# A change to a kernel

A Trainium2 kernel in raw Bass. Each change is traced through the code before it is run; then its result is given, and at the end why.

## The inputs

From the reference program:

~~~python
D_MODEL = 1024
BATCH = 1
SEQ = 512
DEPTH = 1
SSM_EXPAND = 2
D_INNER = SSM_EXPAND * D_MODEL
SSM_HEAD_DIM = 64
SSM_HEADS = D_INNER // SSM_HEAD_DIM
SSM_GROUPS = 8
SSM_HPG = SSM_HEADS // SSM_GROUPS
SSM_STATE = 128
SSM_CONV = 4
SSM_CHUNK = 128
SSM_XBC = D_INNER + 2 * SSM_GROUPS * SSM_STATE
ATT_HEAD_DIM = 64
ATT_HEADS = D_MODEL // ATT_HEAD_DIM
ATT_KV_GROUPS = 4
ATT_HPG = ATT_HEADS // ATT_KV_GROUPS
D_ATT = ATT_HEADS * ATT_HEAD_DIM
CMP_LEN = 32
CMP_STRIDE = 16
CMP_HIDDEN = 256
SEL_BLOCK = 64
SEL_TOPK = 16
WINDOW = 512
Q_BLOCK = 128
ROPE_THETA = 500000.0
ROPE_DIM = ATT_HEAD_DIM // 4
MLP_HIDDEN = 4 * D_MODEL
NORM_EPS = 1e-6
NEG = -1e30
BIG = 1e30
SPLIT_SIZES = (D_INNER, SSM_XBC, SSM_HEADS, D_ATT, 6 * ATT_KV_GROUPS * ATT_HEAD_DIM, 3 * ATT_HEADS, 2 * D_MODEL)
SPLIT_POINTS = tuple(int(v) for v in np.cumsum(SPLIT_SIZES)[:-1])
IN_COLS = sum(SPLIT_SIZES)
kernel_name = 'hybrid_ssd_nsa_gated_block'
~~~

The reference program's inputs, by name, type and shape:

~~~text
x: float32 [1, 512, 1024]
positions: int32 [1, 512]
g_norm_mix: float32 [1, 1024]
w_in: float32 [1, 1024, 10832]
conv_w: float32 [1, 4, 4096]
conv_b: float32 [1, 4096]
dt_bias: float32 [1, 32]
a_log: float32 [1, 32]
d_skip: float32 [1, 32]
g_ssm_norm: float32 [1, 2048]
w_ssm_branch: float32 [1, 2048, 1024]
cmp_pe_k: float32 [1, 32, 64]
cmp_pe_v: float32 [1, 32, 64]
w_cmp_k1: float32 [1, 2048, 256]
w_cmp_k2: float32 [1, 256, 64]
w_cmp_v1: float32 [1, 2048, 256]
w_cmp_v2: float32 [1, 256, 64]
w_attn_branch: float32 [1, 1024, 1024]
w_o: float32 [1, 1024, 1024]
g_norm_mlp: float32 [1, 1024]
w_up: float32 [1, 1024, 4096]
w_down: float32 [1, 4096, 1024]
g_norm_final: float32 [1024]
~~~

## The kernel

This version passes the check below. Parts that the changes do not touch are left out, as marked.

~~~python
from contextlib import ExitStack
import numpy as np
import concourse.bass as bass
from concourse import mybir
F32 = mybir.dt.float32
F32R = mybir.dt.float32r
BF16 = mybir.dt.bfloat16
I32 = mybir.dt.int32
ALU = mybir.AluOpType
ACT = mybir.ActivationFunctionType
AX = mybir.AxisListType
P = 128
S = 512
D = 1024
KT = D // P
NC = S // P
D_INNER = 2048
HEADS = 32
GROUPS = 8
HPG = HEADS // GROUPS
N_STATE = 128
XBC = D_INNER + 2 * GROUPS * N_STATE
CONV = 4
HD = 64
A_HEADS = 16
KVG = 4
R = A_HEADS // KVG
CMP = (S - 32) // 16 + 1
CMP_HID = 256
HIDDEN = 4 * D
EPS = 1e-6
NEG = -1e30
C_Z = 0
C_XS = D_INNER
C_B = C_XS + D_INNER
C_C = C_B + GROUPS * N_STATE
C_DT = C_XS + XBC
C_Q = C_DT + HEADS
C_KV = C_Q + A_HEADS * HD
C_AG = C_KV + 6 * KVG * HD
C_MIX = C_AG + 3 * A_HEADS
U_SMALL = 0
U_KV = 2
U_Q = U_KV + 12
U_SSM = U_Q + 8
U_MIX = U_SSM + 6 * GROUPS
U_WO = U_MIX + 40
U_MLP = U_WO + 8
UNITS = U_MLP + 64
K_ID, K_TRI, K_STRI, K_PERM, K_CB, K_CM, K_F = 0, 128, 256, 384, 512, 640, 768
K_HALF = 770
K_N = 770 + 128
MAGIC = 12582912.0
TWO_PI = 2 * np.pi
PI_A = 6.28125
PI_B = float(np.float32(np.round((TWO_PI - PI_A) * 2**20) / 2**20))
PI_C = float(TWO_PI - PI_A - PI_B)
SIN_MAX = 3.1415925
# ... lines 59 to 82 left out
    def __init__(self, eng, sem):
        self.eng, self.sem, self.n, self.base = eng, sem, 0, 0
    def __call__(self, ins):
        ins.then_inc(self.sem, 1)
        self.n += 1
    def wait(self):
        self.eng.wait_ge(self.sem, self.base + self.n)
    def loop(self, it, per):
        self.before, self.per = self.n, per
        self.base, self.n = self.before + it * per, 0
    def end(self, rounds):
        assert self.n == self.per, (self.n, self.per)
        self.base, self.n = 0, self.before + rounds * self.per
def build(nc, a, out):
    ctx = ExitStack()
    with ctx:
        sem_names = {}
        def sem(name):
            return ctx.enter_context(nc.semaphore(name))
        at = [16512]
        def sb(name, shape, dt=F32, offset=None):
            size = 4 if dt in (F32, F32R, I32) else 2
            nbytes = (int(np.prod(shape[1:])) * size + 31) // 32 * 32
            where = at[0] if offset is None else offset
            if offset is None:
                at[0] += nbytes
            assert where + nbytes <= 229344, (name, where + nbytes)
            return nc.alloc_sbuf_tensor_at(name, list(shape), dt, offset=where)
# ... lines 111 to 130 left out
        whi = [sb(f"whi{i}", [P, KT * P], F32R) for i in range(2)]
        wlo = [sb(f"wlo{i}", [P, KT * P], F32R) for i in range(2)]
# ... lines 133 to 148 left out
        at[0] = region
# ... lines 150 to 155 left out
        at[0] = region + 2 * 4 * NC * D + 4 * D + 8 * 4 * S + 3 * 4 * S
# ... lines 157 to 169 left out
        at[0] = region + 2 * 4 * NC * D
# ... lines 171 to 178 left out
        at[0] = hid_at
# ... lines 180 to 186 left out
        at[0] = kcx_at
# ... lines 188 to 190 left out
        at[0] = region + 2 * 4 * NC * D + 4 * D + 8 * 4 * S + 3 * 4 * S
# ... lines 192 to 201 left out
        at[0] = region
# ... lines 203 to 221 left out
        at[0] = after_y
# ... lines 223 to 227 left out
        at[0] = region
# ... lines 229 to 233 left out
        at[0] = after_y
# ... lines 235 to 237 left out
        at[0] = mix_end
        gfin = sb("gfin", [P, D])
        stat2 = sb("stat2", [P, 2, 24])
        V_CW, V_CB, V_GMIX, V_GSSM, V_GMLP, V_PE, V_D = 0, 128, 160, 168, 184, 192, 224
        bank = [ctx.enter_context(nc.psum_tensor(f"bank{i}", [P, 512], F32)) for i in range(8)]
        raw_loaded = [sem(f"raw_loaded{i}") for i in range(2)]
        whi_ready = sem("whi_ready")
# ... lines 245 to 348 left out
        yn_ready = sem("yn_ready")
# ... lines 350 to 380 left out
        def columns(weight, row0, col, width=P):
            return weight[row0:row0 + D, bass.ds(col, width)].rearrange("(k p) n -> p k n", p=P)
        def h_bank(k):
            return bank[(0, 1, 3, 4, 5, 6, 7, 2)[k]]
        def h2_bank(k):
            return bank[(2, 3, 0, 1, 4, 5, 6, 7)[k]]
        PAIRS = 2 * NC * KVG * 2
        def pair(n):
            return n // 32, n // 8 % 4, n // 2 % 4, n % 2
        def width(n):
            return (pair(n)[1] + 1) * P
        def narrow(n):
            return width(n) <= 256
# ... lines 394 to 411 left out
        def cmp_pair(c):
            return 8 * c - 2 if c else 1
# ... lines 414 to 430 left out
        def turned_bank(k):
            return bank[4 + k % 2]
        WO_ORDER = (0, 1, 2, 3)
        DOWN_ORDER = (2, 3, 0, 1)
        def wait_sum(eng, n, sums, done):
            if n < NC - 1:
                eng.wait_ge(sum_done, sums + (n + 1))
            else:
                eng.wait_ge(unit_done, done)
        block = ctx.enter_context(nc.Block())
        @block.sync
        def _(sp):
# ... lines 443 to 460 left out
            sp.dma_start(pos_i[:], a["positions"].to_broadcast([P, S])).then_inc(small_loaded, 16)
            def load(u, slot, source):
                if not (isinstance(u, int) and u < 2):
                    sp.wait_ge(wlo_ready, u - 1)
                dst = raw[slot][:].rearrange("p (k n) -> p k n", k=source.shape[1])
                sp.dma_start(dst, source).then_inc(raw_loaded[slot], 16)
            load(0, 0, columns(w_in, 0, C_DT))
            load(1, 1, columns(w_in, 0, C_AG))
# ... lines 469 to 498 left out
            def rows(weight, row, half):
                return weight[bass.ds(row, 2 * P), half * 512:(half + 1) * 512].rearrange("(k p) n -> p k n", p=P)
# ... lines 501 to 516 left out
        def loaded(u):
            return 16 * (u // 2 + 1)
        KV_LANDED = loaded(U_Q - 1)
        SSM_LANDED = KV_LANDED + 128 + 16
        MIX_LANDED = SSM_LANDED + 16 * 3 * GROUPS
        WO_LANDED = MIX_LANDED + 16 * 20
        MLP_LANDED = WO_LANDED + 16 * 4
        Z_READ = U_Q // 2 + 1
        @block.gpsimd
        def _(pool):
            nc.gpsimd.memset(ones[:], 1.0).then_inc(ones_set, 1)
            nc.gpsimd.memset(mean_ssm[:], GROUPS / D_INNER).then_inc(ones_set, 1)
            nc.gpsimd.memset(eps_col[:], EPS).then_inc(ones_set, 1)
            def low(slot):
                nc.gpsimd.tensor_tensor(wlo[slot][:], raw[slot][:], whi[slot][:].bitcast(F32),
                                        ALU.subtract).then_inc(wlo_ready, 1)
            with pool.Fori(0, U_SSM // 2 + 1) as two:
                for slot in range(2):
                    pool.wait_ge(whi_ready, two * 2 + (slot + 1))
                    low(slot)
            for n in range(PAIRS):
# ... lines 538 to 545 left out
            with pool.Fori(U_SSM // 2 + 1, UNITS // 2) as two:
                for slot in range(2):
                    pool.wait_ge(whi_ready, two * 2 + (slot + 1))
                    low(slot)
        @block.scalar
        def _(act):
            def split(u, slot, landed):
                act.wait_ge(raw_loaded[slot], landed)
                if not (isinstance(u, int) and u < 2):
                    act.wait_ge(unit_done, u - 1)
                nc.scalar.activation(whi[slot][:], raw[slot][:], ACT.Copy).then_inc(whi_ready, 1)
            act.wait_ge(ones_set, 3)
            nc.scalar.activation(stat[:, 4:5], eps_col[:, 0:1], ACT.Sqrt)
# ... lines 559 to 627 left out
            def high_q(u):
                act.wait_ge(q_ready, u + 1)
                for e in range(2):
                    rows = slice(e * HD, (e + 1) * HD)
                    nc.scalar.activation(q_hl[rows, 2 * u + e, :], vtmp[rows, u % 2, :], ACT.Copy).then_inc(qhi_ready, 1)
            for u in range(8):
                act.wait_ge(unit_done, U_Q + u + 1)
                act.wait_ge(raw_loaded[u % 2], KV_LANDED + 32 * (u // 2 + 2) if u < 6 else KV_LANDED + 128 + 16)
                nc.scalar.activation(whi[u % 2][:], raw[u % 2][:], ACT.Copy).then_inc(whi_ready, 1)
                if u >= 4:
                    act.wait_ge(cs_ready, u // 2 - 1)
# ... lines 639 to 643 left out
            def cmp_exp(c):
                act.wait_ge(cs_centred, c + 1)
                nc.scalar.activation(cp[:, 1], cp[:, 0], ACT.Exp).then_inc(cs_exp, 1)
            def exp(n, r2):
                at_step = 2 * n + r2
                act.wait_ge(max_ready, scored[n][r2])
                if at_step == 4:
                    act.wait_ge(qlo_ready, 16)
                if at_step >= 6:
                    act.wait_ge(prob_turned, turn_no[n - 3][r2 if not narrow(n - 3) else 0] + 1)
                b, off = score_place[n][r2]
                nc.scalar.activation(prob[at_step % 6][:, 0:width(n)], bank[b][:, off:off + width(n)], ACT.Exp,
                                     bias=nmax[:, at_step % 8:at_step % 8 + 1],
                                     accum_out=esum[:, at_step % 8:at_step % 8 + 1]).then_inc(exp_ready, 1)
            def high_out(a):
                rr, i, g, _ = pair(2 * a)
                act.wait_ge(o_done, a + 1)
                nc.scalar.activation(o_hi[:, rr + 2 * g, i * P:(i + 1) * P],
                                     bank[6 + a % 2][:, 0:P], ACT.Copy).then_inc(ohi_ready, 1)
            def copy_cmp(c):
                act.wait_ge(prob_turned, cmp_no[c] + 1)
                if c >= NC:
                    act.wait_ge(o_done, 4 * (c - NC) + 4)
                nc.scalar.activation(pcT[c % NC][:].rearrange("p t k -> p (t k)"),
                                     turned_bank(cmp_no[c])[:, 0:256], ACT.Copy).then_inc(pT_act, 1)
            def copy_turned(n):
                rr = pair(n)[0]
                if narrow(n):
                    if n % 2:
                        return
                    to = pT[rr][:, 2 * (n % 2):2 * (n % 2) + 2, 0:width(n)]
                else:
                    to = pT[rr][:, 2 * (n % 2), 0:width(n)]
                act.wait_ge(prob_turned, turn_no[n][0] + 1)
                if n >= 2:
# ... lines 679 to 682 left out
                else:
                    src = src[:, 0:width(n)]
                nc.scalar.activation(to, src, ACT.Copy).then_inc(pT_act, 1)
            for m in ahead[0]:
                for r2 in range(2):
                    exp(m, r2)
            cmp_exp(0)
            for n in range(PAIRS):
                for m in ahead[n + 1]:
                    if not narrow(m):
                        exp(m, 0)
                        exp(m, 1)
# ... lines 695 to 706 left out
            high_out(PAIRS // 2 - 1)
            def split_next(landed, done, slot):
                act.wait_ge(unit_done, done)
                act.wait_ge(raw_loaded[slot], landed)
                nc.scalar.activation(whi[slot][:], raw[slot][:], ACT.Copy).then_inc(whi_ready, 1)
            def norm_root(g, sums=2):
                act.wait_ge(yms_done, g + 1)
                nc.scalar.activation(rs, bank[sums][:], ACT.Ln, bias=eps_col[:, 0:1]).then_inc(yln_ready, 1)
                act.wait_ge(yln_ready, g + 1)
                nc.scalar.activation(rs, rs, ACT.Exp, scale=-0.5).then_inc(yrs_ready, 1)
            def high_y(g):
                for j in range(2):
                    act.wait_ge(yn_ready, g * 2 + (j + 1))
                    nc.scalar.activation(y_hi[:, bass.ds(g * 2 + j, 1), :], yt[:, j:j + 1, :], ACT.Copy).then_inc(yhi_ready, 1)
            def squares(g):
                for j in range(2):
                    act.wait_ge(y_gated, g * 2 + (j + 1))
                    nc.scalar.activation(sq[:, j, :], yt[:, j, :], ACT.Square).then_inc(ysq_ready, 1)
            def group(g, first):
                def arrive(j):
                    split_next(g * 48 + (SSM_LANDED + 16 * (j // 2 + 1)), g * 6 + (U_SSM + j + 1), j % 2)
                def tile_of(j):
                    return g * 2 + j if j < 2 else g + (16 if j == 2 else 24)
                def conv_first(j):
                    nc.scalar.activation(grp[:, j, :], bank[j % 2][:], ACT.Identity,
                                         scale=vt[:, bass.ds(tile_of(j) + (V_CW + 3 * 32), 1)],
                                         bias=vt[:, bass.ds(tile_of(j) + V_CB, 1)]).then_inc(conv_begun, 1)
                def conv_silu(j):
                    act.wait_ge(conv_summed, g * 4 + (j + 1))
                    nc.scalar.activation(grp[:, j, :], grp[:, j, :], ACT.Silu).then_inc(conv_ready, 1)
                def seg_exp(c):
                    act.wait_ge(seg_summed, g * 4 + (c + 1))
                    nc.scalar.activation(mdec[:, c].rearrange("p h l -> p (h l)"), bank[6 + c % 2][:],
                                         ACT.Exp).then_inc(dec_exp, 1)
                arrive(0)
                if not first:
                    act.wait_ge(ssm_steps, g * 8 - 4)
                conv_first(0)
                if not first:
                    squares(g - 1)
                for j in range(1, 4):
                    arrive(j)
                    conv_first(j)
                    if j == 1 and not first:
                        norm_root(g - 1)
                    seg_exp(j - 1)
                    if j == 1 and not first:
                        high_y(g - 1)
                seg_exp(3)
                for j in range(4):
                    conv_silu(j)
                arrive(4)
                nc.scalar.activation(grp[:, 4, :], bank[0][:], ACT.Silu).then_inc(unit_read[0], 1)
                act.wait_ge(b_turned, g + 1)
                nc.scalar.activation(btok[:].rearrange("p c n -> p (c n)"), bank[4][:], ACT.Copy).then_inc(btok_ready, 1)
                arrive(5)
                nc.scalar.activation(grp[:, 5, :], bank[1][:], ACT.Silu).then_inc(unit_read[1], 1)
                for j in range(2):
                    act.wait_ge(eo_summed, g * 2 + (j + 1))
                    nc.scalar.activation(eo[:, j, :], bank[6 + j][:, P:S], ACT.Exp).then_inc(eo_ready, 1)
            group(0, first=True)
            with act.Fori(1, GROUPS) as g:
                group(g, first=False)
            def mix(m, first):
                for t in range(2):
                    for i in range(5):
                        j = 5 * t + i
                        split_next(m * 80 + (MIX_LANDED + 16 * (j // 2 + 1)), m * 10 + (U_MIX + j + 1), j % 2)
                        if i < 2:
                            nc.scalar.activation(sig[:, i, :], bank[4 * t + i][:], ACT.Sigmoid).then_inc(mix_sig, 1)
                        if first and j == 0:
                            squares(GROUPS - 1)
                        if first and j == 2:
                            norm_root(GROUPS - 1, sums=6)
                            high_y(GROUPS - 1)
                    act.wait_ge(mix_sum, m * 2 + (t + 1))
                    nc.scalar.activation(m_hi[:, bass.ds(m * 2 + t, 1), :], mt[:, 0:1, :], ACT.Copy).then_inc(mhi_ready, 1)
            mix(0, first=True)
            with act.Fori(1, 4) as m:
                mix(m, first=False)
            def square2(i, half, n, c):
                m = NC * half + n
                if m >= 2:
                    act.wait_ge(n2_sumsq[i], m - 1)
                nc.scalar.activation(junk2[:, m % 2, :], x1[:, c, half * 512:half * 512 + 512],
                                     ACT.Square, accum_out=stat2[:, i, 8 * half + c:8 * half + c + 1]).then_inc(n2_sumsq[i], 1)
            def root_table(i):
                nc.scalar.activation(stat2[:, i, 20:21], eps_col[:, 0:1], ACT.Sqrt)
            def second_half(i, order, ready, count, src, sem_to):
                def scale(n):
                    c = order[n]
                    act.wait_ge(n2_rstd[i], n + 1)
                    nc.scalar.activation(xn2[:, c, 0:512], src[:, c, 0:512], ACT.Copy,
                                         scale=stat2[:, i, 12 + c:13 + c]).then_inc(sem_to, 1)
# ... lines 801 to 810 left out
            def split_wo(j):
                split_next(WO_LANDED + 16 * (j // 2 + 1), U_WO + j + 1, j % 2)
# ... lines 813 to 827 left out
                def split_mlp(j):
                    split_next(q * 128 + (MLP_LANDED + 16 * (j // 2 + 1)), q * 16 + (U_MLP + j + 1), j % 2)
# ... lines 830 to 843 left out
            with act.Fori(0, 3) as q:
                quarter(q, last=False)
            quarter(3, last=True)
            act.wait_ge(xg_ready, NC)
            second_half(1, DOWN_ORDER, down_added, 4 + 3 * 2 * NC + NC, xn2, out_first)
        @block.vector
        def _(dve):
            step = Steps(dve, dve_steps)
            V = nc.vector
# ... lines 853 to 917 left out
            def blocks(i):
                if i == 0:
                    V.memset(hid[:], 0.0).then_inc(hid_zeroed, 1)
                    V.memset(kc[:], 0.0).then_inc(hid_zeroed, 1)
                else:
                    dve.wait_ge(hid_summed, 1)
                for jj in range(16):
                    V.tensor_scalar(blk[:, jj, 0:KVG * CMP].rearrange("p (g k) -> p g k", g=KVG),
                                    kcx[:, i, :, 2 * jj:2 * jj + 16 * (CMP - 1) + 1:16],
                                    vt[:, V_PE + 16 * i + jj:V_PE + 16 * i + jj + 1], None,
                                    ALU.add).then_inc(blk_ready, 1)
# ... lines 929 to 997 left out
            def cos_q(u):
                dve.wait_ge(q_copied, u + 1)
                if u >= 2:
                    dve.wait_ge(qlo_ready, 2 * u - 2)
                V.scalar_tensor_tensor(vtmp[:, u % 2, :], bank[u % 2][:], float(HD) ** -0.5, ropeC[:],
                                       ALU.mult, ALU.mult).then_inc(q_cos_ready, 1)
            def rope_q(u):
                dve.wait_ge(q_swapped, u + 1)
                if u:
                    dve.wait_ge(q_ready, u)
                roped = vtmp[:, u % 2, :]
                step(V.tensor_tensor(rtmp[:], bank[6 + u % 2][:], ropeS[:], ALU.mult))
                dve.wait_ge(q_cos_ready, u + 1)
                step.wait()
                V.tensor_tensor(roped, roped, rtmp[:], ALU.add).then_inc(q_ready, 1)
            def low_q(u):
                for e in range(2):
                    rows = slice(e * HD, (e + 1) * HD)
                    dve.wait_ge(qhi_ready, 2 * u + e + 1)
                    V.tensor_tensor(q_hl[(1 - e) * HD:(2 - e) * HD, 2 * u + e, :], vtmp[rows, u % 2, :],
                                    q_hl[rows, 2 * u + e, :].bitcast(F32), ALU.subtract).then_inc(qlo_ready, 1)
            def cmp_read(rr, pp):
                dve.wait_ge(cs_ready, rr * 2 + (pp + 1))
                for e in range(2):
                    V.tensor_tensor(cs[:, rr, e, :, 2 * pp:2 * pp + 2],
                                    bank[4 + pp][:].rearrange("p (i h e k) -> p i h e k", i=NC, e=2, k=32)[:, :, :, e],
                                    cbias[:].unsqueeze(2).to_broadcast([P, NC, 2, 32]),
                                    ALU.add).then_inc(cs_read, 1)
            def cmp_centre(c):
                rr, i = divmod(c, NC)
                if c:
                    dve.wait_ge(prob_turned, cmp_no[c - 1] + 1)
                else:
                    dve.wait_ge(cs_read, 8)
                step(V.tensor_reduce(cst8[:, 3, :].rearrange("p (e h) -> p e h", e=2), cs[:, rr, :, i], AX.X, ALU.max))
                step.wait()
                V.tensor_tensor(cp[:, 0].rearrange("p (e h) k -> p e h k", e=2), cs[:, rr, :, i],
                                cst8[:, 3, :].rearrange("p (e h) -> p e h", e=2).unsqueeze(3).to_broadcast([P, 2, 4, 32]),
                                ALU.subtract).then_inc(cs_centred, 1)
            def cmp_probs(c):
                rr, i = divmod(c, NC)
                dve.wait_ge(cs_exp, c + 1)
                step(V.tensor_reduce(cst8[:, 0, :], cp[:, 1], AX.X, ALU.add))
                step(V.tensor_tensor(cp[:, 0], cp[:, 1], cmask[:, i, :].unsqueeze(1).to_broadcast([P, 8, 32]),
                                     ALU.mult))
                step.wait()
                step(V.reciprocal(cst8[:, 1, :], cst8[:, 0, :]))
                step.wait()
                gates = gate[:, i, 0:16].rearrange("p (m e r) -> p e m r", m=2, e=2)[:, :, :, 2 * rr:2 * rr + 2]
                step(V.tensor_tensor(cst8[:, 2, :].rearrange("p (e m r) -> p e m r", e=2, m=2),
                                     cst8[:, 1, :].rearrange("p (e m r) -> p e m r", e=2, m=2), gates, ALU.mult))
                step.wait()
                V.tensor_tensor(cp[:, 2], cp[:, 0], cst8[:, 2, :].unsqueeze(2).to_broadcast([P, 8, 32]),
                                ALU.mult).then_inc(cp_ready, 1)
# ... lines 1052 to 1064 left out
            def over_sum(n):
                dve.wait_ge(exp_ready, 2 * n + 2)
                if n >= 4:
                    dve.wait_ge(prob_ready, 2 * n - 6)
                at_step = 2 * n % 8
                V.reciprocal(rsum[:, at_step:at_step + 2], esum[:, at_step:at_step + 2]).then_inc(over_sum_ready, 1)
# ... lines 1071 to 1083 left out
            def low_out(a):
                rr, i, g, _ = pair(2 * a)
                dve.wait_ge(ohi_ready, a + 1)
                where = (slice(None), rr + 2 * g, slice(i * P, (i + 1) * P))
                V.tensor_tensor(o_lo[where], bank[6 + a % 2][:, 0:P], o_hi[where].bitcast(F32),
                                ALU.subtract).then_inc(olo_ready, 1)
# ... lines 1090 to 1105 left out
            for n in range(PAIRS):
                for m in ahead[n + 1]:
                    row_max(m)
                if n + 1 < PAIRS:
                    over_sum(n + 1)
                if n == 0:
                    cmp_probs(0)
                copy_turned(n)
                if n % 2 == 1 and n >= 3:
                    low_out((n - 3) // 2)
                if n % 8 == 1 and n < 57:
                    cmp_centre(n // 8 + 1)
                if n % 8 == 3 and n < 59:
                    cmp_probs(n // 8 + 1)
            low_out(PAIRS // 2 - 1)
            def norm_tail(g):
                dve.wait_ge(y_gated, g * 2 + 2)
                dve.wait_ge(yrs_ready, g + 1)
                for j in range(2):
                    V.scalar_tensor_tensor(yt[:, j, :], yt[:, j, :], vt[:, bass.ds(g * 2 + (V_GSSM + j), 1)], rs,
                                           ALU.mult, ALU.mult).then_inc(yn_ready, 1)
                for j in range(2):
                    where = bass.ds(g * 2 + j, 1)
                    dve.wait_ge(yhi_ready, g * 2 + (j + 1))
                    dve.wait_ge(yn_ready, g * 2 + (j + 1))
                    V.tensor_tensor(y_lo[:, where, :], yt[:, j:j + 1, :], y_hi[:, where, :].bitcast(F32),
                                    ALU.subtract).then_inc(ylo_ready, 1)
            steps = Steps(dve, ssm_steps)
            dve.wait_ge(dta_split, 3)
            def gated(g):
                for j in range(2):
                    dve.wait_ge(eo_ready, g * 2 + (j + 1))
                    dve.wait_ge(yo_done, g * 2 + (j + 1))
                    steps(V.tensor_tensor(eo[:, j, :], bank[4 + j][:, P:S], eo[:, j, :], ALU.mult))
                    steps.wait()
                    steps(V.tensor_tensor(yt[:, j, P:S], yt[:, j, P:S], eo[:, j, :], ALU.add))
                    dve.wait_ge(unit_read[j], g + Z_READ)
                    steps.wait()
                    V.tensor_tensor(yt[:, j, :], yt[:, j, :], grp[:, 4 + j, :], ALU.mult).then_inc(y_gated, 1)
            def group(g, first):
                steps.n, steps.base = 0, 0 if first else g * 8 - 4
                heads = bass.ds(g * HPG, HPG)
                def seg_operand(c):
                    if c or not first:
                        dve.wait_ge(seg_summed, g * 4 + c)
                    for part, to in enumerate((seg_hi, seg_lo)):
                        V.tensor_tensor(to[:], tri.unsqueeze(1).to_broadcast([P, HPG, P]),
                                        dta_parts[:, part, c, heads].bitcast(F32).unsqueeze(2).to_broadcast([P, HPG, P]),
                                        ALU.mult).then_inc(segr_ready, 1)
                def conv(j):
                    tile = g * 2 + j if j < 2 else g + (16 if j == 2 else 24)
                    dve.wait_ge(conv_begun, g * 4 + (j + 1))
                    for back in range(1, CONV):
                        ins = V.scalar_tensor_tensor(
                            grp[:, j, back:S], bank[j % 2][:, 0:S - back],
                            vt[:, bass.ds(tile + (V_CW + (CONV - 1 - back) * 32), 1)],
                            grp[:, j, back:S], ALU.mult, ALU.add)
                        if back < CONV - 1:
                            ins.then_inc(conv_step, 1)
                            dve.wait_ge(conv_step, g * 8 + (j * 2 + back))
                        else:
                            ins.then_inc(conv_summed, 1)
                seg_operand(0)
                if not first:
                    gated(g - 1)
                conv(0)
                seg_operand(1)
                conv(1)
                seg_operand(2)
                if not first:
                    norm_tail(g - 1)
                V.tensor_copy(dtab[:].rearrange("p c (h d) -> p c h d", h=HPG),
                              dtT[:, 1, 1:NC, heads].unsqueeze(3).to_broadcast([P, NC - 1, HPG, HD])).then_inc(dtab_ready, 1)
                conv(2)
                seg_operand(3)
                conv(3)
                for n in range(2):
                    dve.wait_ge(x_turned, g * 2 + (n + 1))
                    src = bank[2 + n][:].rearrange("p (c h d) -> p c h d", c=2, h=HPG)
                    V.tensor_tensor(xdt[:, 2 * n:2 * n + 2].rearrange("p c (h d) -> p c h d", h=HPG), src,
                                    dtT[:, 0, 2 * n:2 * n + 2, heads].unsqueeze(3).to_broadcast([P, 2, HPG, HD]),
                                    ALU.mult).then_inc(xdt_ready, 1)
                    w = 2 - n
                    V.tensor_tensor(xdd[:, 2 * n:2 * n + w].rearrange("p c (h d) -> p c h d", h=HPG), src[:, 0:w],
                                    dd[:, 2 * n:2 * n + w, heads].unsqueeze(3).to_broadcast([P, w, HPG, HD]),
                                    ALU.mult).then_inc(xdd_ready, 1)
                dve.wait_ge(cb_done, g + 1)
                V.tensor_tensor(cbm[:], bank[5][:].rearrange("p (c l) -> p c l", c=NC),
                                tri.unsqueeze(1).to_broadcast([P, NC, P]), ALU.mult).then_inc(cbm_ready, 1)
                dve.wait_ge(cbm_ready, g + 1)
                for c in range(NC):
                    dve.wait_ge(dec_exp, g * 4 + (c + 1))
# ... lines 1198 to 1205 left out
                                          decs[:, 1, c, heads].unsqueeze(2).to_broadcast([P, HPG, HD]), ALU.mult))
                    steps.wait()
                    V.tensor_tensor(prev[:, c, :], prev[:, c, :], bank[4 + c // 2][:, (c % 2) * 256:(c % 2) * 256 + 256],
                                    ALU.add).then_inc(prev_ready, 1)
                for j in range(2):
                    dve.wait_ge(yd_done, g * 2 + (j + 1))
                    steps(V.scalar_tensor_tensor(yt[:, j, :], grp[:, j, :], vt[:, bass.ds(g * 2 + (V_D + j), 1)],
                                                 bank[2 + j][:], ALU.mult, ALU.add))
                assert steps.n == (4 if first else 8)
            group(0, first=True)
            with dve.Fori(1, GROUPS) as g:
                group(g, first=False)
            dve.sem_inc(mlo_ready, 2)
            steps.n, steps.base = 0, GROUPS * 8 - 4
            gated(GROUPS - 1)
            norm_tail(GROUPS - 1)
            with dve.Fori(0, 4) as m:
                for t in range(2):
                    dve.wait_ge(mix_sig, m * 4 + (2 * t + 2))
                    dve.wait_ge(mlo_ready, m * 2 + (t + 2))
                    for i, done in ((1, 3), (0, 5)):
                        dve.wait_ge(unit_done, m * 10 + (U_MIX + 5 * t + done))
                        V.tensor_tensor(mt[:, i, :], bank[4 * t + 3 - i][:], sig[:, i, :], ALU.mult).then_inc(mix_part, 1)
                    dve.wait_ge(mix_part, m * 4 + (2 * t + 2))
                    V.tensor_tensor(mt[:, 0, :], mt[:, 0, :], mt[:, 1, :], ALU.add).then_inc(mix_sum, 1)
                    where = bass.ds(m * 2 + t, 1)
                    dve.wait_ge(mhi_ready, m * 2 + (t + 1))
                    V.tensor_tensor(m_lo[:, where, :], mt[:, 0:1, :], m_hi[:, where, :].bitcast(F32),
                                    ALU.subtract).then_inc(mlo_ready, 1)
            dve.sem_inc(down_added, 4)
            dve.wait_ge(x1_loaded, 16)
            def before_roots(i):
                dve.wait_ge(n2_sumsq[i], NC)
                V.tensor_scalar(stat2[:, i, 4:8], stat2[:, i, 0:4], 1.0 / D, EPS, ALU.mult, ALU.add).then_inc(n2_pre[i], 1)
            def one_over(i, n, c):
                dve.wait_ge(n2_rms[i], n + 1)
                V.reciprocal(stat2[:, i, 12 + c:13 + c], stat2[:, i, 16 + c:17 + c]).then_inc(n2_rstd[i], 1)
                dve.wait_ge(n2_rstd[i], n + 1)
                return stat2[:, i, 12 + c:13 + c]
            def normed(n):
                c = WO_ORDER[n]
                V.tensor_scalar(xn2[:, c, 512:D], x1[:, c, 512:D], one_over(0, n, c), None, ALU.mult).then_inc(xn2_ready, 1)
# ... lines 1248 to 1261 left out
            def final(n):
                c = DOWN_ORDER[n]
                V.scalar_tensor_tensor(xn2[:, c, 512:D], x1[:, c, 512:D], one_over(1, n, c), gfin[:, 512:D],
                                       ALU.mult, ALU.mult).then_inc(out_ready, 1)
# ... lines 1266 to 1291 left out
            with dve.Fori(0, 3) as q:
                quarter(q, last=False)
            quarter(3, last=True)
            final(NC - 1)
        @block.tensor
        def _(pe):
            T = nc.tensor
            def unit(u, slot, read=None, landing=None):
                pe.wait_ge(whi_ready, u + 1)
                if read is not None:
                    pe.wait_ge(unit_read[slot], read)
                for k in range(KT):
                    if landing is not None:
                        pe.wait_ge(landing, k + 1)
                    for n, part in enumerate((h_hi, h_lo)):
                        T.matmul(bank[slot][:], whi[slot][:, k * P:(k + 1) * P], part[:, k, :],
                                 start=(k == 0 and n == 0), stop=False)
                pe.wait_ge(wlo_ready, u + 1)
                for k in range(KT):
                    mm = T.matmul(bank[slot][:], wlo[slot][:, k * P:(k + 1) * P], h_hi[:, k, :],
                                  start=False, stop=(k == KT - 1))
                mm.then_inc(unit_done, 1)
            pe.wait_ge(const_loaded, 16)
# ... lines 1315 to 1333 left out
            def swap(src, bank_to, signal):
                T.matmul(bank_to[:], perm, src, start=True, stop=True).then_inc(signal, 1)
            def turn_v(b, pp):
                pe.wait_ge(unit_read[(U_KV + 4 * b + 6 + pp) % 2], (U_KV + 4 * b + 6 + pp) // 2 + 1)
                if b:
                    pe.wait_ge(v_ready, pp + 1)
                elif pp == 0:
                    pe.wait_ge(gate_ready, 1)
                for c in range(NC):
                    mm = T.transpose(bank[4 + pp][:, c * P:(c + 1) * P], vtmp[:, pp, c * P:(c + 1) * P], ident)
                mm.then_inc(v_turned, 1)
            def swap_k(b, pp):
                pe.wait_ge(unit_read[(U_KV + 4 * b + 4 + pp) % 2], (U_KV + 4 * b + 4 + pp) // 2 + 1)
                if b:
                    pe.wait_ge(k_ready, pp + 1)
                swap(kT[:, b, pp, :], bank[6 + pp], k_swapped)
# ... lines 1350 to 1407 left out
            def q_unit(u):
                if u < 2:
                    pe.wait_ge(unit_read[u], U_Q // 2)
                else:
                    pe.wait_ge(q_copied, u - 1)
                    pe.wait_ge(q_cos_ready, u - 1)
                unit(U_Q + u, u % 2)
            def swap_q(u):
                if u >= 2:
                    pe.wait_ge(q_ready, u - 1)
                pe.wait_ge(q_copied, u + 1)
                swap(q_s[:, u % 4, :], bank[6 + u % 2], q_swapped)
            def cmp_scores(rr, pp):
                pe.wait_ge(q_copied, rr * 4 + (2 * pp + 2))
                if rr:
                    pe.wait_ge(cs_read, 2 * pp + 2)
                for i in range(NC):
                    for r2 in range(2):
                        n = (i * 2 + r2) * 64
                        w = min(P, S - n)
                        mm = T.matmul(bank[4 + pp][:, n:n + w], q_s[:, 2 * pp + r2, i * P:(i + 1) * P],
                                      kc[:, pp, 0:w], start=True, stop=True)
                mm.then_inc(cs_ready, 1)
            def scores(n):
# ... lines 1432 to 1434 left out
                for r2 in range(2):
                    u = rr * 4 + 2 * pp + r2
                    b, off = score_place[n][r2]
                    if n < 64 and i == 0 and br == 0:
                        pe.wait_ge(qlo_ready, 2 * u + 2)
                    if r2 == 0 or not narrow(n):
                        if score_free[n][r2]:
                            pe.wait_ge(exp_ready, score_free[n][r2])
                    for part in kk[br]:
                        T.matmul(bank[b][:, off:off + w], q_hl[:, 2 * u + e, i * P:(i + 1) * P], part[:, g, 0:w],
                                 start=(part is kk[br][0] and off == 0), stop=(part is kk[br][1]),
                                 skip_group_check=narrow(n))
                    if not narrow(n):
                        T.matmul(bank[b][:, i * P:(i + 1) * P], ident_bf[:], causal_bf[:],
                                 start=False, stop=True, skip_group_check=True).then_inc(s_ready, 1)
                if narrow(n):
                    T.matmul(bank[b][:, 0:2 * w].rearrange("p (r k) -> p r k", r=2)[:, :, i * P:(i + 1) * P], ident_bf[:],
                             causal_bf[:].unsqueeze(1).to_broadcast([P, 2, P]),
                             start=False, stop=True, skip_group_check=True).then_inc(s_ready, 1)
            def turn_to(k):
                if k >= 2:
                    pe.wait_ge(*copied[k - 2])
                else:
                    pe.wait_ge(cs_read, 8)
                return turned_bank(k)
            def turn_cmp(c):
                pe.wait_ge(cp_ready, c + 1)
                to = turn_to(cmp_no[c])
                for t in range(2):
                    mm = T.transpose(to[:, t * P:(t + 1) * P],
                                     cp[:, 2, 4 * t:4 * t + 4, :].rearrange("p h k -> p (h k)"), ident)
                mm.then_inc(prob_turned, 1)
            def turn(n):
                i = pair(n)[1]
                for r2 in range(2):
                    pe.wait_ge(prob_ready, 2 * n + r2 + 1)
                    if r2 == 0 or not narrow(n):
                        to = turn_to(turn_no[n][r2])
                    off = r2 * width(n) if narrow(n) else 0
                    for t in range(i + 1):
                        mm = T.transpose(to[:, off + t * P:off + (t + 1) * P],
                                         prob[(2 * n + r2) % 6][:, t * P:(t + 1) * P], ident)
                    if r2 or not narrow(n):
                        mm.then_inc(prob_turned, 1)
            def weigh(n):
# ... lines 1480 to 1493 left out
                if br:
# ... lines 1495 to 1497 left out
                    T.matmul(bank[6 + a % 2][:, 0:P], vcd[:, g, :], pcT[i][:, g % 2, :],
                             start=False, stop=True, skip_group_check=True).then_inc(o_done, 1)
            q_unit(0)
            pe.wait_ge(kvc_ready, 6)
# ... lines 1502 to 1523 left out
            def from_state(g):
                pe.wait_ge(prev_ready, g * 3 + 3)
                for j in range(2):
                    for c in range(1, NC):
                        mm = T.matmul(bank[4 + j][:, c * P:(c + 1) * P], prev[:, c - 1, j * P:(j + 1) * P],
                                      grp[:, 3, c * P:(c + 1) * P], start=True, stop=True)
                    mm.then_inc(yo_done, 1)
            def norm_sum(g, sums=2):
                for j in range(2):
                    pe.wait_ge(ysq_ready, g * 2 + (j + 1))
                    mm = T.matmul(bank[sums][:], mean_ssm[:], sq[:, j, :], start=(j == 0), stop=(j == 1))
                mm.then_inc(yms_done, 1)
            def group(g, first):
                def group_unit(j):
                    if j < 2:
                        pe.wait_ge(unit_read[j], g + Z_READ - 1)
                    else:
                        pe.wait_ge(conv_summed, g * 4 + (j - 1))
                    unit(g * 6 + (U_SSM + j), j % 2)
                def seg(c):
                    pe.wait_ge(segr_ready, g * 8 + (2 * c + 2))
                    if c >= 2:
                        pe.wait_ge(dec_exp, g * 4 + (c - 1))
                    elif first:
                        pe.wait_ge(olo_ready, PAIRS // 2)
                    else:
                        pe.wait_ge(eo_ready, g * 2 - 1 + c)
                    for part in (seg_hi, seg_lo):
                        mm = T.matmul(bank[6 + c % 2][:], stri_r[:], part[:].rearrange("p h l -> p (h l)"),
                                      start=(part is seg_hi), stop=(part is seg_lo))
                    mm.then_inc(seg_summed, 1)
                group_unit(0)
                if not first:
                    from_state(g - 1)
                seg(0)
                for j in range(1, 4):
                    group_unit(j)
                    if j == 1 and not first:
                        norm_sum(g - 1)
                    seg(j)
                group_unit(4)
                if not first:
                    pe.wait_ge(yrs_ready, g)
                pe.wait_ge(conv_ready, g * 4 + 2)
                for n in range(2):
                    for c in range(2 * n, 2 * n + 2):
                        for j in range(2):
                            mm = T.transpose(bank[2 + n][:, (c % 2) * 256 + j * P:(c % 2) * 256 + (j + 1) * P],
                                             grp[:, j, c * P:(c + 1) * P], ident)
                    mm.then_inc(x_turned, 1)
                pe.wait_ge(conv_ready, g * 4 + 3)
                for c in range(NC):
                    mm = T.transpose(bank[4][:, c * P:(c + 1) * P], grp[:, 2, c * P:(c + 1) * P], ident)
                mm.then_inc(b_turned, 1)
                pe.wait_ge(conv_ready, g * 4 + 4)
# ... lines 1579 to 1597 left out
                    mm.then_inc(yd_done, 1)
                for j in range(2):
                    for c in range(1, NC):
                        mm = T.matmul(bank[6 + j][:, c * P:(c + 1) * P], dtab[:, c - 1, j * P:(j + 1) * P], tri,
                                      start=True, stop=True)
                    mm.then_inc(eo_summed, 1)
            group(0, first=True)
            with pe.Fori(1, GROUPS) as g:
                group(g, first=False)
            def product(u, slot, to, hi, lo, k0, start, stop, landing=None):
                pe.wait_ge(whi_ready, u + 1)
                for k in range(KT):
                    if landing is not None:
                        pe.wait_ge(landing, k + 1)
                    for n, part in enumerate((hi, lo)):
                        T.matmul(to[:], whi[slot][:, k * P:(k + 1) * P], part[:, k0 + k, :],
                                 start=(start and k == 0 and n == 0), stop=False)
                pe.wait_ge(wlo_ready, u + 1)
                for k in range(KT):
                    mm = T.matmul(to[:], wlo[slot][:, k * P:(k + 1) * P], hi[:, k0 + k, :],
                                  start=False, stop=(stop and k == KT - 1))
                mm.then_inc(unit_done, 1)
            def product_rows(u, slot, banks, hi, lo, kb, order):
                def high(c):
                    for k in range(2):
                        for n, part in enumerate((hi, lo)):
                            T.matmul(banks[c][:], part[:, 2 * kb + k, c * P:(c + 1) * P],
                                     whi[slot][:, k * 512:(k + 1) * 512],
                                     start=(kb == 0 and k == 0 and n == 0), stop=False)
                def low(c):
                    for k in range(2):
                        mm = T.matmul(banks[c][:], hi[:, 2 * kb + k, c * P:(c + 1) * P],
                                      wlo[slot][:, k * 512:(k + 1) * 512], start=False, stop=(kb == 3 and k == 1))
                    return mm
                pe.wait_ge(whi_ready, u + 1)
                if kb < 3:
                    for c in order:
                        high(c)
                    pe.wait_ge(wlo_ready, u + 1)
                    for c in order:
                        mm = low(c)
                else:
                    pe.wait_ge(wlo_ready, u + 1)
                    for c in order:
                        high(c)
                        mm = low(c)
                        if c != order[-1]:
                            mm.then_inc(sum_done, 1)
                mm.then_inc(unit_done, 1)
            def mix(m, first):
                for t in range(2):
                    pe.wait_ge(mlo_ready, m * 2 + (t + 1))
                    for i, (hi, lo, k0, start, stop) in enumerate((
                            (h_hi, h_lo, 0, True, True), (h_hi, h_lo, 0, True, True), (o_hi, o_lo, 0, True, True),
                            (y_hi, y_lo, 0, True, False), (y_hi, y_lo, KT, False, True))):
                        j = 5 * t + i
                        if first and j in (3, 4):
                            pe.wait_ge(ylo_ready, GROUPS if j == 3 else 2 * GROUPS)
                        product(m * 10 + (U_MIX + j), j % 2, bank[4 * t + min(i, 3)], hi, lo, k0, start, stop)
                        if first and j == 0:
                            from_state(GROUPS - 1)
                        if first and j == 1:
                            pe.wait_ge(eo_ready, 2 * GROUPS)
                            norm_sum(GROUPS - 1, sums=6)
            pe.wait_ge(unit_read[0], U_Q // 2 + GROUPS)
            pe.wait_ge(unit_read[1], U_Q // 2 + GROUPS)
            mix(0, first=True)
            with pe.Fori(1, 4) as m:
                mix(m, first=False)
            for j in range(8):
                half, kb = divmod(j, 4)
                if kb == 3 and half == 0:
                    pe.wait_ge(mlo_ready, KT + 2)
                elif kb == 0 and half == 0:
                    pe.wait_ge(mlo_ready, KT + 1)
                product_rows(U_WO + j, j % 2, bank[4 * half:4 * half + 4], m_hi, m_lo, kb, WO_ORDER)
            def turn_h2(k, c):
                return T.transpose(h2_bank(k)[:, c * P:(c + 1) * P], xn2[:, c, k * P:(k + 1) * P], ident)
# ... lines 1676 to 1702 left out
def kernel(**inputs):
# ... lines 1704 to 1706 left out
    from concourse.bass_utils import run_bass_kernel_spmd as _run
    nc = _bacc.Bacc("TRN2", target_bir_lowering=False, num_devices=1)
    arrays, args = {}, {}
    inputs = dict(inputs, consts=shape_constants())
    for name, value in inputs.items():
        v = _np.ascontiguousarray(value)
        arrays[f"in_{name}"] = v
        args[name] = nc.dram_tensor(f"in_{name}", v.shape, _mybir.dt.from_np(v.dtype), kind="ExternalInput").ap()
    out = nc.dram_tensor("out", (1, S, D), F32, kind="ExternalOutput").ap()
# ... lines 1716 to 1719 left out
~~~

## The check

Each version is built for the chip and then run in the instruction-level simulator with its race detector on. The run must end, and the outputs must be finite and agree with the reference within bounds. A version can fail by a data race, a semaphore race, a deadlock, NaN or inf, wrong values, a read of memory that it has not written, or a refusal by the build. The simulator fills memory that was never written with NaN and refuses most reads of bytes that still belong to an earlier tile.

## Change 1, to the kernel above

~~~diff
--- before.py
+++ after.py
@@ -1610,12 +1610,14 @@
                     if landing is not None:
                         pe.wait_ge(landing, k + 1)
                     for n, part in enumerate((hi, lo)):
-                        T.matmul(to[:], whi[slot][:, k * P:(k + 1) * P], part[:, k0 + k, :],
-                                 start=(start and k == 0 and n == 0), stop=False)
+                        for e in range(2):
+                            T.matmul(to[:], whi[slot][e * HD:(e + 1) * HD, k * P:(k + 1) * P],
+                                     part[e * HD:(e + 1) * HD, k0 + k, :], start=(start and k == 0 and n == 0 and e == 0), stop=False)
                 pe.wait_ge(wlo_ready, u + 1)
                 for k in range(KT):
-                    mm = T.matmul(to[:], wlo[slot][:, k * P:(k + 1) * P], hi[:, k0 + k, :],
-                                  start=False, stop=(stop and k == KT - 1))
+                    for e in range(2):
+                        mm = T.matmul(to[:], wlo[slot][e * HD:(e + 1) * HD, k * P:(k + 1) * P],
+                                      hi[e * HD:(e + 1) * HD, k0 + k, :], start=False, stop=(stop and k == KT - 1 and e == 1))
                 mm.then_inc(unit_done, 1)
             def product_rows(u, slot, banks, hi, lo, kb, order):
                 def high(c):
~~~

### Trace

1. The diff, in order, all inside `product` on TensorE.
- First part: each `whi` matmul into `to[:]` becomes two, `e = 0, 1`, reading partitions `e*64:(e+1)*64` of `whi[slot]` and of `part` (`hi`, `lo`). `start` gains `e == 0`.
- Second part: the same split for `wlo[slot]` against `hi`. `stop` gains `e == 1`. `mm.then_inc(unit_done, 1)` stays on the last matmul.
- Touched: PSUM `to`, which is `bank[4 * t + min(i, 3)]` in `mix`; SBUF `whi`, `wlo`, `h_*`, `o_*`, `y_*`. No semaphore, wait or allocation is added. Any further caller is left out.

2. Arithmetic. Is the contraction still complete? `HD = 64`, so `e=0` covers partitions 0:64 and `e=1` covers 64:128, with the same slice on both operands. `lhsT.T @ rhs` over 128 rows equals the sum of the two half products. The stationary operand is [64, 128], the moving one [64, 512], and the output is [128, 512] fp32, one 2 KiB bank. The sum holds the same terms; only the rounding order moves.

3. Flags, run by hand. First call, m=0, t=0, i=0: `to = bank[0]`, start and stop True. The order is (k0,n0,e0) start=True, (k0,n0,e1) False, (k0,n1,e0) False, on to 32 matmuls, then 16 on `wlo`, with stop only at (k7,e1). For i=3: `bank[3]`, k0=0, start True, stop False. For i=4: `bank[3]`, k0=8, start False throughout, stop at the end. Last call, m=3, t=1, i=4: `bank[7]`, `u = 30 + U_MIX + 9`, slot 1. Each group has one start, on its first matmul, which writes all 128 partitions and 512 columns. The written-bits are therefore set before (k0,n0,e1) adds, provided the two land in turn.

4. Semaphores. `unit_done` still gains 1 per call, so `act.wait_ge(unit_done, done)` in `split_next` and `dve.wait_ge(unit_done, m * 10 + (U_MIX + 5 * t + done))` keep their counts. Does the last matmul still cover the earlier ones? The Trainium skill, TensorE: Matmul & The Clock Gate, states that matmuls start and end in program order even across tiles, and that one increment on the last is sound. Readers of the bank and the rewriters of `whi` and `wlo` stay ordered.

5. Reads. The bytes read are the same as before, behind `pe.wait_ge(whi_ready, u + 1)`, `pe.wait_ge(wlo_ready, u + 1)` and the `ylo_ready` wait in `mix`. `split_next` writes `whi[slot][:]` whole and `low` writes `wlo[slot][:]` whole, so both partition halves hold data at the first read.

6. Operand legality. Both operands start at partition 0 for `e=0` and at 64 for `e=1`, and the output starts at partition 0. The same TensorE page lists 0/32/64/96 as the tile positions, with the row taken from where the operands start. So `e=0` runs at row tile 0 and `e=1` at row tile 64, both legal positions. The operands are float32r. On float32r with 64 rows at partition 64, the Trainium skill does not say.

7. Neighbours on the engine. Step 6 puts consecutive matmuls in different row tiles. In the first call, (k0,n0,e0) from rows 0:64 writes `bank[0]`, all four quadrants and 512 columns. The next instruction, (k0,n0,e1) from rows 64:128, writes the same bank, quadrants and columns. Does anything separate them? No `then_inc` sits on the first and no `wait_ge` precedes the second. The only waits are `whi_ready`, the optional `landing` before each k, and `wlo_ready`, and none counts a matmul's completion.

8. Does program order suffice? Order of start and end is not exclusion: matmuls in distinct row tiles run concurrently, a few nanoseconds apart, per the page cited in step 4. The Trainium skill, PSUM — Partial Sum Buffer, states that different row tiles cannot access one bank at the same time, that software must synchronise them, and that such writes raised the collision error at four or more fp32 columns per matmul. Here there are 512. The proviso of step 3 fails. Before the change every matmul spanned all 128 rows, a single tile. Now each call alternates tiles 47 times over 48 matmuls, all into one bank.

9. Weighing. Values, counts and space are unchanged, so deadlock, NaN and unwritten reads are not expected. The unsynchronised pair of row-tile writes into `bank[0]` occurs on every schedule, at the first two matmuls of `mix(0, first=True)`, or earlier should unseen lines call `product`. A build refusal of the pattern or of the half-height float32r operand would come first, but no printed line establishes one. The forecast is a PSUM bank conflict between the `e=0` and `e=1` matmuls.

Verdict before the run: it fails with a data race (chance of passing: 27 in 100).

### Result

The version failed with a data race.

~~~text
PsumBankConflict: PSUM bank conflict (core 0): PE WRITE(bank0) and the earlier PE WRITE(bank0) both use PSUM bank 0, partitions 0-31, and nothing orders them: the earlier instruction is PE instruction #3352 and engine PE is only synchronized with PE instructions through #3345. PSUM collision: two Tensor Engine matmuls from different row tiles (stationary operands at SBUF partitions 0 and 64, tiling mode 64x128) write the same PSUM bank quadrant (partitions 0-127 and 0-127) without ordering. The PE array runs different row tiles of one tiling mode concurrently; on trn2 this is NRT error 1004 (PSUM_COLLISION) at 4 or more fp32 columns per matmul and silently wrong sums at 1-2 columns.
Prior Instruction I-7027 :  PE Matmult wait:S[whi_ready]>=71 out=[dt.float32@bank0_set:[[512, 128], [1, 512]]] in=[dt.float32r@h_hi_69_set:[[4096, 64], [1, 512]], dt.float32r@whi0_65_set:[[1024, 64], [1, 128]]] start_tensor_calc=True stop_tensor_calc=False tile_size=(64, 128) tile_position=(0, 0) 
Current Instruction I-7028 :  PE Matmult out=[dt.float32@bank0_set:[[512, 128], [1, 512]]] in=[dt.float32r@h_hi_69_set+262144:[[4096, 64], [1, 512]], dt.float32r@whi0_65_set+65536:[[1024, 64], [1, 128]]] start_tensor_calc=False stop_tensor_calc=False tile_size=(64, 128) tile_position=(64, 0) 
~~~

## Trying a fix

Step 8 found this: the message's I-7027 (PE instruction #3352, tile position (0, 0)) and I-7028 (tile position (64, 0)) write `bank0`, while PE is synchronized only through #3345. In `product`, every tile change on one bank, also from `i=3` to `i=4` on `bank[3]`, needs a completion wait or an explicit drain.

~~~diff
--- before.py
+++ after.py
@@ -243,4 +243,5 @@
         raw_loaded = [sem(f"raw_loaded{i}") for i in range(2)]
         whi_ready = sem("whi_ready")
+        half_done = sem("half_done")
         wlo_ready = sem("wlo_ready")
         unit_done = sem("unit_done")
@@ -1606,18 +1607,22 @@
                 group(g, first=False)
             def product(u, slot, to, hi, lo, k0, start, stop, landing=None):
+                pe.wait_ge(unit_done, u)
                 pe.wait_ge(whi_ready, u + 1)
-                for k in range(KT):
-                    if landing is not None:
-                        pe.wait_ge(landing, k + 1)
-                    for n, part in enumerate((hi, lo)):
-                        for e in range(2):
-                            T.matmul(to[:], whi[slot][e * HD:(e + 1) * HD, k * P:(k + 1) * P],
-                                     part[e * HD:(e + 1) * HD, k0 + k, :], start=(start and k == 0 and n == 0 and e == 0), stop=False)
-                pe.wait_ge(wlo_ready, u + 1)
-                for k in range(KT):
-                    for e in range(2):
-                        mm = T.matmul(to[:], wlo[slot][e * HD:(e + 1) * HD, k * P:(k + 1) * P],
-                                      hi[e * HD:(e + 1) * HD, k0 + k, :], start=False, stop=(stop and k == KT - 1 and e == 1))
-                mm.then_inc(unit_done, 1)
+                for e in range(2):
+                    rows = slice(e * HD, (e + 1) * HD)
+                    if e:
+                        pe.wait_ge(half_done, u - (U_MIX - 1))
+                    for k in range(KT):
+                        if landing is not None and e == 0:
+                            pe.wait_ge(landing, k + 1)
+                        for n, part in enumerate((hi, lo)):
+                            T.matmul(to[:], whi[slot][rows, k * P:(k + 1) * P], part[rows, k0 + k, :],
+                                     start=(start and k == 0 and n == 0 and e == 0), stop=False)
+                    if e == 0:
+                        pe.wait_ge(wlo_ready, u + 1)
+                    for k in range(KT):
+                        mm = T.matmul(to[:], wlo[slot][rows, k * P:(k + 1) * P], hi[rows, k0 + k, :],
+                                      start=False, stop=(stop and k == KT - 1 and e == 1))
+                    mm.then_inc(unit_done if e else half_done, 1)
             def product_rows(u, slot, banks, hi, lo, kb, order):
                 def high(c):
@@ -1647,4 +1652,5 @@
                             mm.then_inc(sum_done, 1)
                 mm.then_inc(unit_done, 1)
+                pe.sem_inc(half_done, 1)
             def mix(m, first):
                 for t in range(2):
~~~

Each call now changes row tile once, behind `half_done`, and begins after the previous unit through `unit_done`. The increment in `product_rows` keeps the `half_done` count equal to the units since `U_MIX`. The main risk is that count: left-out calls likely follow unit order through these two functions, but a unit issued otherwise would deadlock. One extra semaphore should fit. Half-height operands are otherwise unchanged, and the new summing order should stay within bounds. Chance of passing: 84 in 100.

The patched version passed the check.

The run confirms that the build and check accept the waits and the `half_done` counts, calls in left-out lines included, about which the forecast guessed. The fault is cured; the patched version was not run on a chip. The patch orders more than needed: among the calls in `mix`, only `i=4` reuses its predecessor's bank, yet `unit_done` holds each call. Both halves stay split, but their overlap is given up. No run tested either wait alone.

## Why change 1 failed

The rule comes from the Trainium skill, PSUM — Partial Sum Buffer: TensorE writes from different row tiles must not meet in one bank × quadrant, and software has to order them. Queue order does not, because row tiles run concurrently. Before the change each matmul in `product` spanned all 128 rows, so there was no second row tile to collide with. A chip would meet this fault too: the page reports error 1004 at four or more fp32 columns, and each matmul here writes 512.

The trace in hindsight. Steps 7 and 8 decide the case, and they hold. The first run settles the doubt of steps 6 and 9: the build accepted the 64-row float32r operands at partition 64. It also settles "or earlier should unseen lines call `product`": `u = U_MIX` = 2 + 12 + 8 + 48 = 70 gives the wait for 71, so the pair is the first two matmuls of `mix(0, first=True)`. The sum of step 2 lay past the stop of that run; the patched version, which keeps both half products in another order, bears it out. The verdict rested on no left-out line.

To carry over. When a change slices a matmul's contraction into partition ranges starting at different multiples of 32, check whether the resulting row tiles write the same PSUM bank × quadrant. If they do, in one tiling mode, TensorE program order does not keep them apart: look for a wait on the earlier matmul's completion, for an explicit drain, or for separate banks.
